# A change to a kernel

A Trainium2 kernel in raw Bass. Each change is traced through the code before it is run; then its result is given, and at the end why.

## The inputs

From the reference program:

~~~python
D_MODEL = 1024
BATCH = 1
SEQ = 512
DEPTH = 2
DEC_BATCH = 8
DEC_SEQ = 1
PAST_LEN = 2048
PAGE_SIZE = 128
N_MIXERS = 2
NSA_HEADS = 16
NSA_KV_HEADS = 4
HEAD_DIM = 64
NSA_GROUP = NSA_HEADS // NSA_KV_HEADS
NSA_Q = NSA_HEADS * HEAD_DIM
NSA_KV = NSA_KV_HEADS * HEAD_DIM
NSA_IN = NSA_Q + 6 * NSA_KV + 3 * NSA_HEADS
BLOCK = 64
TOP_BLOCKS = 16
N_LOCAL_BLOCKS = 2
WINDOW = 512
QUERY_BLOCK = 16
FORCE_SCORE = 1e4
HGRN_HEADS = 8
HGRN_DK = D_MODEL // HGRN_HEADS
HGRN_DV = D_MODEL // HGRN_HEADS
HGRN_CHUNK = 64
N_BUCKETS = 32
MAX_DISTANCE = 1024
D_FF = ((8 * D_MODEL + 3 * 256 - 1) // (3 * 256)) * 256
N_NSA = (DEPTH + 1) // 2
N_HGRN = DEPTH // 2
kernel_name = "nsa_hgrn2_hybrid_step"
_drawn_inputs = setup_inputs
def setup_inputs(seed: int = 0) -> dict:
    key = jax.random.key(seed)
    ks = jax.random.split(key, 24)
    n_pages = PAST_LEN // PAGE_SIZE
    n_used = DEC_BATCH * n_pages
    pool = n_used + (n_used + 3) // 4
    win_buf = min(WINDOW, PAST_LEN)
    nrm = jax.random.normal
    f32 = jnp.float32
    page_table = jax.random.permutation(ks[0], pool)[:n_used].reshape(DEC_BATCH, n_pages).astype(jnp.int32)
    return {
        "x_prompt": nrm(ks[1], (BATCH, SEQ, D_MODEL), f32),
        "x_sample": nrm(ks[2], (DEC_BATCH, DEC_SEQ, D_MODEL), f32),
        "cache_cmp_kv": nrm(ks[3], (N_NSA, pool, PAGE_SIZE, 2, NSA_KV_HEADS, HEAD_DIM), f32),
        "cache_slc_kv": nrm(ks[4], (N_NSA, pool, PAGE_SIZE, 2, NSA_KV_HEADS, HEAD_DIM), f32),
        "state_win_kv": nrm(ks[5], (N_NSA, DEC_BATCH, win_buf, 2, NSA_KV_HEADS, HEAD_DIM), f32),
        "state_hgrn": 0.5 * nrm(ks[6], (N_HGRN, DEC_BATCH, HGRN_HEADS, HGRN_DK, HGRN_DV), f32),
        "page_table": page_table,
        "norm_w": 1.0 + 0.05 * nrm(ks[7], (DEPTH, 4, D_MODEL), f32),
        "nsa_w_in": nrm(ks[8], (N_NSA, D_MODEL, NSA_IN), f32) * D_MODEL ** -0.5,
        "nsa_w_out": nrm(ks[9], (N_NSA, NSA_Q, D_MODEL), f32) * NSA_Q ** -0.5,
        "nsa_cmp_pe": 0.1 * nrm(ks[10], (N_NSA, 2, BLOCK, HEAD_DIM), f32),
        "nsa_cmp_w1": nrm(ks[11], (N_NSA, 2, BLOCK * HEAD_DIM, HEAD_DIM), f32) * (BLOCK * HEAD_DIM) ** -0.5,
        "nsa_cmp_w2": nrm(ks[12], (N_NSA, 2, HEAD_DIM, HEAD_DIM), f32) * HEAD_DIM ** -0.5,
        "rel_bias": 0.5 * nrm(ks[13], (N_BUCKETS, NSA_HEADS), f32),
        "hgrn_w_in": nrm(ks[14], (N_HGRN, D_MODEL, 4 * D_MODEL), f32) * D_MODEL ** -0.5,
        "hgrn_w_out": nrm(ks[15], (N_HGRN, D_MODEL, D_MODEL), f32) * D_MODEL ** -0.5,
        "hgrn_norm_w": 1.0 + 0.05 * nrm(ks[16], (N_HGRN, HGRN_DV), f32),
        "hgrn_lb_logits": nrm(ks[17], (DEPTH, HGRN_HEADS * HGRN_DK), f32),
        "ffn_w_gu": nrm(ks[18], (DEPTH, D_MODEL, 2 * D_FF), f32) * D_MODEL ** -0.5,
        "ffn_w_down": nrm(ks[19], (DEPTH, D_FF, D_MODEL), f32) * D_FF ** -0.5,
    }
def setup_inputs(seed=0):
    import zlib
    import numpy as np
    out = dict(_drawn_inputs(seed))
    spreads = {}
    factors = {}
    for name, (base, spread) in spreads.items():
        noise = np.random.default_rng([zlib.crc32(name.encode()), seed]).standard_normal(out[name].shape)
        drawn = base * np.exp(spread * noise) if base else spread * noise
        out[name] = __import__('jax').numpy.asarray(drawn.astype(out[name].dtype))
    for name, factor in factors.items():
        out[name] = (out[name] * factor).astype(out[name].dtype)
    return out
~~~

## The kernel

This version passes the check below. Parts that the changes do not touch are left out, as marked.

~~~python
import math
from contextlib import ExitStack
import numpy as np
import concourse.bass as bass
from concourse import mybir
F32 = mybir.dt.float32
F32R = mybir.dt.float32r
I32 = mybir.dt.int32
ALU = mybir.AluOpType
ACT = mybir.ActivationFunctionType
AX = mybir.AxisListType.X
P = 128
D_MODEL = 1024
KC = D_MODEL // P
SEQ = 512
NB = 8
# ... lines 17 to 19 left out
PAST = 2048
PAGES = PAST // P
POOL = 160
HEADS, KVH, HD = 16, 4, 64
# ... lines 24 to 28 left out
WIN = 512
# ... lines 30 to 60 left out
class Core:
    def __init__(self, nc, ctx):
        self.nc = nc
        sb = lambda n, s, d=F32: ctx.enter_context(nc.sbuf_tensor(n, s, d))
        sem = lambda n: ctx.enter_context(nc.semaphore(n))
# ... lines 66 to 80 left out
def pairs(ap):
# ... lines 82 to 104 left out
def linear(c, name, w, n_units, subs, kcs, src, evac, nxt, scale=None, beside=None, norm=None, early=None, late=None, work=None, unrolled=False, first=None, start=0, opening=None, behind=None):
    nc = c.nc
    tiles = n_units * subs
# ... lines 108 to 111 left out
    with ExitStack() as ctx:
        ps = first.ps if first is not None else \
            [ctx.enter_context(nc.psum_tensor(f"{name}_ps{j}", [P, 2, 512], F32)) for j in range(per)]
        if work is not None:
            work.use_banks(ps[2:4])
        wh, wl = first.ws if first is not None else \
            [ctx.enter_context(nc.sbuf_tensor(f"{name}_w_{n}", [P, 2, kcs * P], F32R)) for n in ("hi", "lo")]
        if cut_here:
            xh, xl = [ctx.enter_context(nc.sbuf_tensor(f"{name}_x_{n}", [P, kcs, T], F32R)) for n in ("hi", "lo")]
            x_hi, x_lo = [nc.alloc_semaphore(f"{name}_x_{n}_cut") for n in ("hi", "lo")]
# ... lines 122 to 125 left out
        if norm is not None:
            summed, inverse, rooted, scaled, squared, added, own_done = [nc.alloc_semaphore(f"{name}_{n}") for n in
# ... lines 128 to 189 left out
        def _(sp):
# ... lines 191 to 228 left out
        def _(act):
            def cut(i, s):
                act.wait_ge(c.loaded[s], i * 16 + 16 * base_load[s])
                slot_free(act, i, s)
                act.activation(wh[:, s % 2, 0:kcs * P], c.ring[:, s, 0:kcs * P], ACT.Copy).then_inc(c.hi_cut[s], 1)
            def cut_source():
                if post is not None:
                    root(1)
                for k in range(kcs):
# ... lines 238 to 241 left out
                    act.activation(xh[:, k, :], src[:, k, :], ACT.Copy,
                                   scale=1.0 if scale is None else scale[:, k:k + 1]).then_inc(x_hi, 1)
# ... lines 244 to 259 left out
        def _(dve):
# ... lines 261 to 280 left out
            def inverse_mean(sums):
                own.link(dve.tensor_scalar(pairs(c.rstd[:, :]), sums[:, :, 0:TH], 1.0 / D_MODEL, EPS, ALU.mult, ALU.add))
                dve.reciprocal(c.rstd[:, :], c.rstd[:, :]).then_inc(inverse, 1)
            def update(k):
# ... lines 285 to 288 left out
                if k % 2 == 0:
                    dve.wait_ge(scaled, k + 1)
                    dve.tensor_tensor(src[:, k, :], src[:, k, :], y[:, 0, :], ALU.add).then_inc(x_new[0], 1)
# ... lines 292 to 314 left out
        def _(pool):
            if opening is not None:
                opening.gpsimd(pool)
            if post is not None:
                for k in range(1, kcs, 2):
                    pool.wait_ge(scaled, k + 1)
                    pool.tensor_tensor(src[:, k, :], src[:, k, :], y[:, 1, :], ALU.add).then_inc(x_new[1], 1)
# ... lines 322 to 326 left out
        def _(pe):
# ... lines 328 to 399 left out
def evac_swiglu(c, Hh, Hl, a_t, g_t, sems):
    a_act, made, used = sems
    base_free = list(c.freed)
    def evac(eng, ps, j, i, ready):
        if j is None:
            if eng is c.nc.gpsimd:
                for m in range(2):
                    eng.sem_inc(used[m], 1)
# ... lines 408 to 431 left out
class Crossing:
    def __init__(self, c, name, Y, post_w, scale, xs, bank, sq, ssq, by_pool):
        sem = lambda n: c.nc.alloc_semaphore(f"{name}_{n}")
        self.c, self.Y, self.post_w, self.scale, self.xs = c, Y, post_w, scale, xs
        self.bank, self.sq, self.ssq, self.by_pool = bank, sq, ssq, by_pool
# ... lines 437 to 442 left out
    def add(self, pool, x, total, new):
        pool.wait_ge(self.squared, x + 1)
        pool.wait_ge(self.added, x + 1)
        pool.tensor_tensor(total, total, new, ALU.add).then_inc(self.added, 1)
# ... lines 447 to 450 left out
    def mean(self, dve, own, h):
        r = self.c.rstd[:, COLS[h]]
        own.link(dve.tensor_scalar(r, self.bank[:, h, 0:TH], 1.0 / D_MODEL, EPS, ALU.mult, ALU.add))
        dve.reciprocal(r, r).then_inc(self.inverse, 1)
# ... lines 455 to 474 left out
    def cut(self, act, h, k):
        t = COLS[h]
        act.wait_ge(self.x_new, h * KC + k + 1)
        act.activation(self.xs[0][:, k, t], self.c.X[:, k, t], ACT.Copy, scale=self.scale[:, k:k + 1]).then_inc(self.x_hi, 1)
# ... lines 479 to 488 left out
    def gather(self, pool, k):
        pool.wait_ge(self.x_squared, k + 1)
        total = self.ssq[:, COLS[0]]
        if k == 1:
            pool.wait_ge(self.summed, 1)
            pool.tensor_tensor(total, self.sq[:, 0, :], self.sq[:, 1, :], ALU.add).then_inc(self.x_added, 2)
        else:
            pool.wait_ge(self.x_added, k)
            pool.tensor_tensor(total, total, self.sq[:, k % 2, :], ALU.add).then_inc(self.x_added, 1)
# ... lines 498 to 507 left out
class Layer:
# ... lines 509 to 511 left out
    def __init__(self, c, name, w, nxt, post_w, scale, hidden, xs, ws, sq, ssq, ps, x_ready=None, out=None):
        nc = c.nc
        sem = lambda n: nc.alloc_semaphore(f"{name}_{n}")
# ... lines 515 to 599 left out
    def scalar(self, act):
        c, ps, Y, mid, end = self.c, self.ps, self.c.XW, self.mid, self.end
        def cut(n, slot, at=None, kcs=KC):
# ... lines 603 to 607 left out
            act.activation(self.w_hi[slot][:, 0:kcs * P], c.ring[:, s, 0:kcs * P], ACT.Copy).then_inc(c.hi_cut[s], 1)
        def out(n, half=None):
# ... lines 610 to 619 left out
            act.activation(y, src, ACT.Copy).then_inc(self.half_out if first else c.psum_free[j], 1)
        def down_out(u, half=None):
# ... lines 622 to 627 left out
            act.activation(y, src, ACT.Copy).then_inc(self.down_half_out if first else c.psum_free[j], 1)
        head, tail = slice(0, 2 * P), slice(2 * P, KC * P)
        act.wait_ge(c.loaded[0], 16 * self.loads[0])
        act.activation(self.w_hi[0][:, head], c.ring[:, 0, head], ACT.Copy).then_inc(self.first_hi, 1)
        for k in range(KC):
            act.activation(self.source[0][:, k, :], Y[:, k, :], ACT.Copy).then_inc(self.s_hi, 1)
            if k == 1:
                act.activation(self.w_hi[0][:, tail], c.ring[:, 0, tail], ACT.Copy).then_inc(c.hi_cut[0], 1)
# ... lines 636 to 706 left out
    def vector(self, dve):
# ... lines 708 to 710 left out
        def cut(n, slot, at=None, kcs=KC):
# ... lines 712 to 762 left out
        dve.reciprocal(c.rstd[:, :], c.rstd[:, :]).then_inc(mid.inverse, 1)
# ... lines 764 to 811 left out
    def gpsimd(self, pool):
        c, mid, end, ssq = self.c, self.mid, self.end, self.mid.ssq
        def mixed(n, half=None):
# ... lines 815 to 874 left out
        def gate_up(bank, slot, halves=(0, 1), first=None, each=None):
# ... lines 876 to 976 left out
CHUNKS = ((0, 16), (1, 16), (2, 11), (3, 11), (0, 10), (1, 16), (3, 16), (2, 11), (0, 11), (1, 10))
# ... lines 978 to 980 left out
    return sum(n for _, n in CHUNKS[:g])
# ... lines 982 to 985 left out
class Attention:
    def __init__(self, c, ctx, HT, kcT, vcS, arena):
# ... lines 988 to 993 left out
        self.T_bias = carve(self.rows_c, NB * 4 * P, 2, 2, SEQ)
        self.Vtok = carve(self.rows_c, NB * 4 * P + 4 * SEQ, TILES, 4 * P)
        self.qz = carve(HT[:, CK_U:CK_U + 4, :].rearrange("p u t -> p (u t)"), 0, 512)
        self.gT = sb("gT", [P, TILES, 48])
# ... lines 998 to 1000 left out
        self.bias = sb("sample_bias", [P, PAST + WIN + NBLK + 1])
# ... lines 1002 to 1005 left out
        self.bias_in = [nc.alloc_semaphore(f"bias_tiles{x}_loaded") for x in range(2)]
def load_bias_tiles(eng, d, at, u):
    src = bass.AP(d["bias_skew"].tensor, P - 1 + 2 * u * SKEW, [[HEADS * SKEW - 1, P], [SKEW, 2], [1, SEQ]])
    eng.dma_start(at.T_bias[:, u % 2], src).then_inc(at.bias_in[u % 2], 16)
class Opening:
    def __init__(self, c, d, tabs, oh, R, loaded, small, row_out):
        nc = c.nc
        sem = lambda n: nc.alloc_semaphore(f"opening_{n}")
# ... lines 1014 to 1036 left out
    def gpsimd(self, pool):
        c = self.c
        pool.memset(c.ones[:, :], 1.0).then_inc(self.ones_made, 1)
        for s in range(RING - 1):
            pool.sem_inc(c.psum_free[s], 1)
# ... lines 1042 to 1048 left out
    def rows(self, eng, bank):
# ... lines 1050 to 1059 left out
def compress(c, d, at, tabs, first_in, ring_in, w1, w1_in, kcBD, v_rep, skew_out, kv_saved):
# ... lines 1061 to 1065 left out
    with ExitStack() as ctx:
        sem = lambda n: nc.alloc_semaphore(f"cmp_{n}")
# ... lines 1068 to 1086 left out
        rows_in = [[sem(f"rows{s}_loaded_by_{q}") for s in range(4)] for q in ("sp", "pool")]
        chunk_done = [sem(f"rows{s}_products") for s in range(4)]
# ... lines 1089 to 1096 left out
        far_biased, far_out = sem("sample_bias"), sem("sample_bias_copied")
        scores, shifted, expd, probs, turned, turned_out, bd_done = [sem(n) for n in
# ... lines 1099 to 1102 left out
        rows = lambda g: flat[CHUNKS[g][0]].rearrange("p (g n) -> p g n", n=512)
# ... lines 1104 to 1123 left out
        def _(sp):
# ... lines 1125 to 1133 left out
            sp.dma_start(at.bias[0:N_BUCKETS + 1, :], d["onehot_sample"]).then_inc(far_onehots, 16)
# ... lines 1135 to 1142 left out
            sp.dma_start(at.slots[2], d["win_kv"][WIN_BANKS - 1]).then_inc(at.slot_in[2], 16)
# ... lines 1144 to 1153 left out
        def _(pool):
# ... lines 1155 to 1157 left out
        def _(pe):
            def chunk(g):
# ... lines 1160 to 1166 left out
                for t in range(TP):
                    for kv in range(2):
                        col = kv * 256 + t * 8
# ... lines 1170 to 1202 left out
            def turn_scores():
                pe.wait_ge(bias_out, 1)
                pe.wait_ge(tok_out, 2)
                for r in range(2):
# ... lines 1207 to 1209 left out
                    mm.then_inc(scores, 1)
# ... lines 1211 to 1253 left out
            mm.then_inc(turned, 1)
# ... lines 1255 to 1267 left out
        def _(act):
# ... lines 1269 to 1278 left out
            act.activation(pe_w[:, 0:1], b[1][:, PR:PR + 1], ACT.Copy).then_inc(pe_out, 1)
# ... lines 1280 to 1287 left out
            for r in range(2):
                act.wait_ge(score_rows, r + 1)
                act.activation(score_row[:, r, :], b[r][:, :], ACT.Copy).then_inc(score_rows_out, 1)
            act.wait_ge(shifted, 1)
            act.activation(S, S, ACT.Exp).then_inc(expd, 1)
            def far(j):
                first, n = FAR[j]
                act.wait_ge(far_biased, j + 1)
                act.activation(at.bias[:, first:first + n], b[4 + j % 2][:, 0:n], ACT.Copy).then_inc(far_out, 1)
# ... lines 1297 to 1304 left out
        def _(dve):
# ... lines 1306 to 1320 left out
            dve.sem_inc(pairs_ready, 1)
            dve.wait_ge(gates_turned, 1)
            dve.tensor_copy(at.gT[:, :, :], b[3][:, 0:192].rearrange("p (i n) -> p i n", i=TILES)).then_inc(gates_out, 1)
# ... lines 1324 to 1333 left out
            dve.sem_inc(bias_out, 1)
# ... lines 1335 to 1340 left out
            dve.sem_inc(kc_ready, 1)
            dve.wait_ge(second, 2)
            own.link(dve.tensor_copy(v_rep[:, :], b[1][:, 0:P]))
            dve.sem_inc(v_copied, 1)
# ... lines 1345 to 1351 left out
            for r in range(2):
                cols = slice(4 * r, 4 * r + 4)
                dve.wait_ge(scores, r + 1)
# ... lines 1355 to 1363 left out
            for g2 in range(2):
                dve.tensor_tensor(at.BDv[:, :, g2, :],
                                  v_rep[:, g2 * HD:(g2 + 1) * HD].unsqueeze(1).broadcast_to([P, 8, HD]),
                                  mask.rearrange("p (c g) -> p c g", g=2)[:, :, g2].unsqueeze(2)
                                  .broadcast_to([P, 8, HD]), ALU.mult).then_inc(bd_done, 1)
            dve.wait_ge(expd, 1)
# ... lines 1370 to 1372 left out
            own.link(dve.tensor_tensor(sm.rearrange("p (i h) -> p i h", i=TILES),
                                       sm.rearrange("p (i h) -> p i h", i=TILES), at.gT[:, :, 0:16], ALU.mult))
            dve.tensor_tensor(S, S, wide(sm), ALU.mult).then_inc(probs, 1)
            dve.wait_ge(turned, 1)
            dve.tensor_copy(at.PT[:, :], b[3][:, :]).then_inc(turned_out, 1)
            dve.wait_ge(kv_saved, 16 * GATE_U)
            own.link(dve.memset(at.qz, 0.0))
            for par in range(2):
                for g in range(GP):
                    for g2 in range(2):
                        rows_g = slice(g2 * HD, (g2 + 1) * HD)
                        first = par * 80 + g * 40 + g2
                        own(dve.tensor_scalar(at.qz[rows_g].rearrange("p (q x) -> p q x", q=4)[:, :, first:first + 7:2],
                                              c.XW[rows_g, g * REP:(g + 1) * REP, SEQ + par:T:2].rearrange("p r q -> p q r"),
                                              HD ** -0.5, None, ALU.mult))
            dve.wait_ge(second, 3)
            own(dve.tensor_copy(at.kcT[:, :], b[0][:, :]))
# ... lines 1390 to 1407 stand in the diff
    NI = 2 * HEADS // 2
    STEPS = 3 * NI
# ... lines 1410 to 1415 stand in the diff
        arena, ring = at.arena, at.ring_flat
        free = HT[:, CK_U:CK_U + 4, :].rearrange("p u t -> p (u t)")
        Sb = [[carve(arena, 4160 + (h * 2 + j) * SEQ, SEQ) for j in range(2)] for h in range(2)]
        E = [[carve(arena, 6208 + (h * 4 + j) * SEQ, SEQ) for j in range(4)] for h in range(2)]
        ET = [[carve(arena, 10304 + (h * 3 + j) * SEQ, SEQ) for j in range(3)] for h in range(2)]
        nm, rs, sc = [carve(arena, 13376 + j * 8 * NI, 8 * NI) for j in range(3)]
        qz, acc_w, O = at.qz, carve(free, 512, 512), carve(free, 1024, 2, 2 * P)
        cmpO, par_ident = carve(free, 1536, 2 * P), carve(free, 1792, 2, P)
        acc_s = HT[:, GATE_U, 0:512]
        Ss, Es = [[carve(ring, 4096 + (j * 2 + k) * P, P) for k in range(2)] for j in range(2)]
        Pcmp, gsum, bmaskT = carve(ring, 4608, 2, P), carve(ring, 4864, P), ring[0:NB, 4992:4992 + P]
        Sc, pc, pcg = [carve(ring, 5120 + j * NBLK, NBLK) for j in range(3)]
        score, drop = [carve(ring, 5216 + j * (NBLK + 1), NBLK + 1) for j in range(2)]
        bmask, top = carve(ring, 5290, NB), carve(ring, 5300, 8)
# ... lines 1430 to 1439 stand in the diff
        weighted, turned, turned_out, mixed = [[sem(f"{n}{h}") for h in range(2)] for n in
            ("weighted", "turned", "turned_out", "mixed")]
        merged, const_in = sem("merged"), sem("constants_loaded")
        blocks_scored, blocks_shifted, blocks_exp, blocks_ready, imp_made, imp_read, selected = [sem(f"blocks_{n}") for n in
            ("scored", "shifted", "exp", "probs", "importance", "importance_read", "selected")]
        s_scored, s_biased, s_exp, s_mixed, s_added, s_done, s_turned, s_own = [sem(f"sample_{n}") for n in
            ("scored", "biased", "exp", "mixed", "added", "summed", "turned", "chain")]
        k_patched, v_patched = sem("window_k_patched"), sem("window_v_patched")
        win_out = [sem(f"window_out{n}") for n in range(WIN_BANKS)]
        block = ctx.enter_context(nc.Block())
        def of(s):
            u, br, b = s // 6, s // 3 % 2, s % 3
            return u, br, STEP_TILES[b]
        def first_unit(s):
            return 8 * (s // 3) + (0, 4, 6)[s % 3]
        def units(s, h):
            _, _, tiles = of(s)
            k, col = first_unit(s) + h * len(tiles), 0
            for x, i in enumerate(tiles):
                w = (i + 1) * P
                yield k + x, i, col, w
# ... lines 1461 to 1467 stand in the diff
        window_of = lambda n: (n + WIN_BANKS - 1) % WIN_BANKS
        bias_at = lambda n: PAST + window_of(n) * P if n < WIN_BANKS else (n - WIN_BANKS) * P
        mixes_to = lambda n: order.index(TURN[n]) + 1
        def loads(n):
            return sum(16 if m < WIN_BANKS else 16 * NB for m in range(n + 1) if slot_of(m) == slot_of(n))
        @block.sync
        def _(sp):
            def load_bank(n):
                x = slot_of(n)
                if n < WIN_BANKS:
                    sp.dma_start(at.slots[x], d["win_kv"][window_of(n)]).then_inc(at.slot_in[x], 16)
                    return
                at_page = [b * PAGES + n - WIN_BANKS for b in range(NB)]
                pages = [sp.value_load(c.pages[0:1, j:j + 1], min_val=0, max_val=POOL - 1) for j in at_page]
                sp.wait_ge(s_mixed, mixes_to(n - SLOTS))
                if n - SLOTS < WIN_BANKS:
# ... lines 1484 to 1496 left out
            for n in range(WIN_BANKS):
                save_window(n)
            for n in range(WIN_BANKS, BANKS):
                load_bank(n)
            sp.wait_ge(s_mixed, BANKS + 1)
            for s in range(RING):
                load_tile(sp, c, d["nsa_w_out"], s, s, KC)
            sp.dma_start(c.X[:, :, :], d["x"]).then_inc(c.x_in, 16)
            for n in range(WIN_BANKS):
                sp.wait_ge(win_out[n], 16)
        @block.tensor
# ... lines 1508 to 1515 stand in the diff
                        mm = pe.matmul(score_bank(s, h)[:, col:col + w], c.XW[rows, u, i * P:(i + 1) * P],
                                       HT[rows, SK_U + 4 * br + u // REP, 0:w], start=True, stop=True)
                    mm.then_inc(scored, 1)
            def turn(s):
                n = bank_of.get(s)
                for h in range(2):
                    pe.wait_ge(weighted[h], s + 1)
                    if s:
                        pe.wait_ge(turned_out[h], s)
                    for j in range(width(s) // P):
                        mm = pe.transpose(ps_t[h][:, j * P:(j + 1) * P], E[h][s % 4][:, j * P:(j + 1) * P], c.ident[:, :])
                    if n is not None and h == 0:
                        pe.wait_ge(s_exp, n + 1)
                        mm = pe.transpose(ps_t[0][:, 3 * P:4 * P], Es[n % 2], c.ident[:, :])
                    if s == BLOCKS_TURN:
                        pe.wait_ge(blocks_ready, 2)
                        mm = pe.transpose(ps_t[h][:, 3 * P:4 * P], Pcmp[:, h], c.ident[:, :])
                    mm.then_inc(turned[h], 1)
            def mix(s):
                u, br, tiles = of(s)
                if s % 6 == 0:
                    if u:
                        pe.wait_ge(merged, u)
                    pe.matmul(ps_o[:, :], at.BDv[:, u].rearrange("p g n -> p (g n)"), at.PT[:, :], start=True, stop=False,
                              skip_group_check=True)
                for h in range(2):
                    pe.wait_ge(turned_out[h], s + 1)
                if s in bank_of:
                    sample_mix(bank_of[s], s)
                if s == BLOCKS_TURN:
                    blocks_mix(s)
                v = at.Vtok[:, :, :].rearrange("p j (b n) -> p j b n", b=2)[:, :, br]
                vcol = u // REP * P
                col = 0
                for i in tiles:
                    for j in range(i + 1):
                        for h in range(2):
                            mm = pe.matmul(ps_o[h * HD:(h + 1) * HD, i * P:(i + 1) * P],
                                           v[:, j, vcol + h * HD:vcol + (h + 1) * HD],
                                           ET[h][s % 3][:, col + j * P:col + (j + 1) * P], start=False,
                                           stop=s % 6 == 5 and j == i, skip_group_check=True)
                            if i == tiles[-1] and j == i:
                                mm.then_inc(mixed[h], 1)
                    col += (i + 1) * P
            def sample_products(out, n_cols, key):
                for par in range(2):
                    for g in range(GP):
                        for q in range(4):
                            first = q * P + par * 64 + g * 32
# ... lines 1565 to 1577 stand in the diff
                    pe.wait_ge(s_added, e)
                else:
                    pe.wait_ge(imp_read, 1)
            def sample_mix(n, s):
                values_free(s)
                if n == 0:
                    pe.wait_ge(v_patched, 16)
                for par in range(2):
                    for q in range(4):
                        mm = pe.matmul(ps_v[32 * q:32 * q + 32, par * 2 * P:(par + 1) * 2 * P],
                                       ET[0][s % 3][:, 3 * P + 32 * q:3 * P + 32 * q + 32], values(n, 2 * q + par),
                                       start=True, stop=True, skip_group_check=True)
                mm.then_inc(s_mixed, 1)
            def blocks_mix(s):
                values_free(s)
                for par in range(2):
                    pe.matmul(ps_v[:, 0:2 * P], ET[par][s % 3][:, 3 * P:4 * P],
                              at.vcS[:, :].rearrange("p (g x n) -> p x g n", g=GP, x=2)[:, par], start=par == 0, stop=par == 1,
                              skip_group_check=True)
                pe.matmul(ps_v[:, 2 * P:4 * P], bmaskT, at.Vnew[:, 0:2 * P], start=True, stop=True, skip_group_check=True)\
                  .then_inc(s_mixed, 1)
            def blocks_scores():
                sample_products(ps_v, NBLK, lambda b, g: at.kcT[:, b * PAGES * 4:(b + 1) * PAGES * 4]
# ... lines 1601 to 1665 stand in the diff
            pool.dma_start(at.slots[slot_of(0)][P - 1:P, :, 2 * P:4 * P], at.Vnew[:, 2 * P:4 * P]).then_inc(v_patched, 16)
            for s in range(STEPS):
                pool.wait_ge(scale_ready, s + 1)
                for h in range(2):
                    for k, i, col, w in units(s, h):
                        ins = pool.tensor_scalar(E[h][s % 4][:, col:col + w], E[h][s % 4][:, col:col + w], sc[:, k:k + 1], None,
                                                 ALU.mult)
                    ins.then_inc(weighted[h], 1)
# ... lines 1674 to 1680 stand in the diff
                if n == WIN_BANKS:
                    dve.wait_ge(selected, DROP_PARTS)
# ... lines 1683 to 1689 stand in the diff
                dve.wait_ge(s_mixed, e + 1)
                win = n < WIN_BANKS
                acc, l = (acc_w, total[:, 0:1]) if win else (acc_s, total[:, 1:2])
                dve.wait_ge(s_exp, n + 1)
                if n == 0:
                    own(dve.tensor_copy(l, rows_sum[:, 0:1]))
                    dve.tensor_copy(acc, ps_v[:, :]).then_inc(s_added, 1)
                else:
# ... lines 1698 to 1700 left out
                    own(dve.scalar_tensor_tensor(l, l, fade[:, n:n + 1], rows_sum[:, n:n + 1], ALU.mult, ALU.add))
                    dve.scalar_tensor_tensor(acc, acc, fade[:, n:n + 1], ps_v[:, :], ALU.mult, ALU.add).then_inc(s_added, 1)
# ... lines 1703 to 1709 left out
            def blocks_first():
                col = PAST + WIN
# ... lines 1712 to 1716 left out
            def blocks_second():
                dve.wait_ge(const_in, 64)
                dve.wait_ge(blocks_exp, 1)
                own.link(dve.reciprocal(cmp_sum[:, :], cmp_sum[:, :]))
                dve.tensor_scalar(pc, pc, cmp_sum[:, :], None, ALU.mult).then_inc(blocks_ready, 1)
                dve.wait_ge(blocks_ready, 1)
                own.link(dve.tensor_scalar(pcg, pc, at.gates[:, 0:1], None, ALU.mult))
                for par in range(2):
                    own(dve.tensor_tensor(Pcmp[:, par].rearrange("p (b n) -> p b n", b=NB),
                                          pcg[:, par:NBLK:2].unsqueeze(1).broadcast_to([P, NB, PAGES]),
                                          bmask.unsqueeze(2).broadcast_to([P, NB, PAGES]), ALU.mult))
                own.wait()
                dve.sem_inc(blocks_ready, 1)
# ... lines 1730 to 1739 left out
            def drop_blocks(part):
                n = NBLK // DROP_PARTS
                blocks = slice(part * n, (part + 1) * n)
                far = at.bias[:, 0:PAST].rearrange("p (n t) -> p n t", t=BLOCK)[:, blocks]
                dve.tensor_tensor(far, far, drop[:, blocks].unsqueeze(2).broadcast_to([P, n, BLOCK]), ALU.add)\
                   .then_inc(selected, 1)
            def patch_window():
                n = 0
# ... lines 1748 to 1801 stand in the diff
            for j, r in ((0, 2), (1, 1)):
                own(dve.tensor_tensor(total[:, j:j + 1], total[:, j:j + 1], at.gates[:, r:r + 1], ALU.mult))
            own.wait()
            own.link(dve.tensor_scalar(O.rearrange("p a n -> p (a n)"), acc_w, total[:, 0:1], None, ALU.mult))
            own.link(dve.scalar_tensor_tensor(O.rearrange("p a n -> p (a n)"), acc_s, total[:, 1:2],
                                              O.rearrange("p a n -> p (a n)"), ALU.mult, ALU.add))
            dve.tensor_tensor(O, O, cmpO.unsqueeze(1).broadcast_to([P, 2, 2 * P]), ALU.add).then_inc(s_done, 1)
            dve.wait_ge(s_turned, 1)
            for g2 in range(2):
                rows = slice(g2 * HD, (g2 + 1) * HD)
# ... lines 1812 to 1818 stand in the diff
        c.loads[s] += 1
class Recurrence:
    def __init__(self, c, ctx, d, gate, onw):
        nc = c.nc
        sb = lambda n, s, t=F32: ctx.enter_context(nc.sbuf_tensor(f"rec_{n}", s, t))
        sem = lambda n: nc.alloc_semaphore(f"rec_{n}")
        sems = lambda n: [sem(f"{n}{j}") for j in range(7)]
# ... lines 1826 to 1869 left out
        self.B0, self.B1, self.turns, self.O = [b[:, j, :] for b in pairs_of_banks for j in range(2)]
# ... lines 1871 to 1880 left out
        at = SEQ - 2 * SEQ // m
# ... lines 1882 to 1885 left out
    def evac(self, eng, ps, j, i, ready):
# ... lines 1887 to 1901 left out
        eng.tensor_tensor(pairs(dst), ps[j][:, :, 0:TH], pairs(c.rstd[:, :]), ALU.mult).then_inc(c.psum_free[j], 1)
# ... lines 1903 to 1938 left out
    def scalar(self, act, n):
# ... lines 1940 to 1942 left out
        if n == 1:
            act.wait_ge(self.lb_shifted, 1)
            act.activation(self.lg[:, :, :], self.lg[:, :, :], ACT.Exp).then_inc(self.lb_exp, 1)
        if phase == 0:
            if 0 <= hb < HH:
# ... lines 1948 to 1950 left out
                act.activation(self.vt[hb % 2][:, :], self.turns, ACT.Copy).then_inc(self.v_out, 1)
            if 0 <= hc < HH:
# ... lines 1953 to 1974 left out
                act.activation(self.kt[:, :], self.turns, ACT.Copy).then_inc(self.ke_out, 1)
# ... lines 1976 to 1979 left out
        if phase == 2:
# ... lines 1981 to 1993 left out
            if 0 <= hc < HH:
                act.wait_ge(self.out_made, hc + 1)
                act.activation(c.XW[:, hc, 0:SEQ], self.O, ACT.Copy).then_inc(self.out_copied, 1)
# ... lines 1997 to 2019 left out
        if n == 32:
# ... lines 2021 to 2023 left out
            act.activation(self.rms_parts[0][:, :], self.rms[:, :], ACT.Copy).then_inc(self.rms_hi, 1)
# ... lines 2025 to 2028 left out
    def pick_rows(self, act, h):
        act.wait_ge(self.s_out_made, h + 1)
        act.activation(self.c.XW[:, h, SEQ:T], self.turns[:, 2 * P:4 * P:32], ACT.Copy).then_inc(self.s_out_copied, 1)
# ... lines 2032 to 2154 left out
    def vector(self, dve, n):
# ... lines 2156 to 2161 left out
        if n == 32:
# ... lines 2163 to 2165 left out
            dve.reciprocal(r, r).then_inc(self.inverse, 1)
# ... lines 2167 to 2182 left out
        if phase == 1:
            if period < HH:
# ... lines 2185 to 2188 left out
                dve.tensor_scalar(f[:, 0:SEQ], f[:, 0:SEQ], om, lb, ALU.mult, ALU.add).then_inc(self.f_made, 1)
# ... lines 2190 to 2225 left out
        if phase == 2:
            self.raise_queries(dve, hb, 4)
            if 0 <= hc < HH:
# ... lines 2229 to 2235 left out
                dve.tensor_tensor(self.state[x][:, :, :], self.state[x][:, :, :], vb[:, :, :], ALU.add).then_inc(self.stepped, 1)
# ... lines 2237 to 2244 left out
        bank, K = (self.B0, self.B1)[x // 4], self.K[h % 2]
# ... lines 2246 to 2281 left out
        period, at = tile // HEAD_TILES, 2 * (tile % HEAD_TILES) + second
# ... lines 2283 to 2364 left out
def program(nc, d):
    with ExitStack() as top:
        c = Core(nc, top)
        c.pages = top.enter_context(nc.sbuf_tensor("pages", [1, NB * PAGES], I32))
        onw = top.enter_context(nc.sbuf_tensor("hgrn_norm_w", [P, 1], F32))
        loaded = top.enter_context(nc.semaphore("setup_loaded"))
        c.x_in = top.enter_context(nc.semaphore("x_reloaded"))
        c.XW = top.enter_context(nc.sbuf_tensor("mixer_out", [P, KC, T], F32))
        def layer(i, ctx, banks, w_mix, nxt, scale, x_ready=None, out=None):
# ... lines 2374 to 2382 left out
        with ExitStack() as nsa:
# ... lines 2384 to 2399 left out
            def spread_bias(sp, part):
# ... lines 2401 to 2403 left out
                sp.dma_start(d["bias_skew"][:, part * n:(part + 1) * n],
                             bass.AP(d["bias_scratch"].tensor, part * n * 1024, [[0, P], [1024, n], [1, SKEW]])).then_inc(skew_out, 16)
# ... lines 2406 to 2425 left out
            def store_last(sp, slot):
                pages, tiles = (((0, 2), (18, 19)), ((2, 3), (13, 14, 15)), ((5, 3), (16,)), ((8, 3), (17,)))[slot]
# ... lines 2428 to 2433 left out
            with nc.sbuf_tensor("nsa_in_sq", [P, 2, T], F32) as sq:
# ... lines 2435 to 2572 left out
~~~

## The check

Each version is built for the chip and then run in the instruction-level simulator with its race detector on. The run must end, and the outputs must be finite and agree with the reference within bounds. A version can fail by a data race, a semaphore race, a deadlock, NaN or inf, wrong values, a read of memory that it has not written, or a refusal by the build. The simulator fills memory that was never written with NaN and refuses most reads of bytes that still belong to an earlier tile.

## Change 1, to the kernel above

~~~diff
--- before.py
+++ after.py
@@ -1390,18 +1390,20 @@
             dve.wait_ge(second, 4)
             own.link(dve.tensor_copy(at.vcS[:, :], b[1][:, :]))
 STEP_TILES = ((0, 1), (2,), (3,))
-LAG_T, LAG_O = 3, 4
+PAIRS = 3 * HEADS // 2
 WIN_BANKS, SLC_BANKS = WIN // P, PAST // P
 BANKS = WIN_BANKS + SLC_BANKS
 BLOCKS_TURN = 4
 SLOTS = 4
 DROP_PARTS = 4
 def bank_turns():
-    turns = [0, 1, 3, 6]
-    for k in range(SLC_BANKS):
-        t = max(turns[-1] + 1, int(9 + 2.45 * k))
-        turns.append(t + (t % 3 == 2))
-    return turns
+    return [0, 1, 3, 6, 9, 12, 15, 16, 19, 21, 24, 27, 28, 31, 33, 36, 39, 40, 43, 45]
+def score_pairs(turns):
+    pairs = []
+    for t in reversed(turns):
+        p = (t + 1) // 2
+        pairs.append(min(p, pairs[-1] - 1) if pairs else p)
+    return pairs[::-1]
 def attention(c, d, at):
     nc = c.nc
     HT = at.HT
@@ -1410,6 +1412,7 @@
     TURN = bank_turns()
     bank_of = {t: n for n, t in enumerate(TURN)}
     order = sorted(TURN + [BLOCKS_TURN])
+    scored_in = {p: n for n, p in enumerate(score_pairs(TURN))}
     with ExitStack() as ctx:
         sem = lambda n: nc.alloc_semaphore(f"pa_{n}")
         sb = lambda n, s: ctx.enter_context(nc.sbuf_tensor(f"pa_{n}", s, F32))
@@ -1430,10 +1433,9 @@
         rows_nm, rows_sum, fade = [sb(f"sample_{n}", [P, BANKS]) for n in ("neg_max", "sums", "fade")]
         new_nm, cmp_nm, cmp_sum, weight = [sb(f"sample_{n}", [P, 1]) for n in ("new_neg_max", "cmp_neg_max", "cmp_sum", "weight")]
         total = sb("sample_total", [P, 2])
-        ps_s = [ctx.enter_context(nc.psum_tensor(f"pa_s{j}", [P, 512], F32)) for j in range(3)]
+        ps_s = [ctx.enter_context(nc.psum_tensor(f"pa_s{j}", [P, 512], F32)) for j in range(4)]
         ps_t = [ctx.enter_context(nc.psum_tensor(f"pa_t{h}", [P, 512], F32)) for h in range(2)]
         ps_o = ctx.enter_context(nc.psum_tensor("pa_o", [P, 512], F32))
-        ps_q = ctx.enter_context(nc.psum_tensor("pa_sample_scores", [P, 512], F32))
         ps_v = ctx.enter_context(nc.psum_tensor("pa_sample_values", [P, 512], F32))
         scored, biased, expd, inverted, scale_ready, waited = [sem(n) for n in
             ("scores", "biased", "exp", "inverse_sums", "scale_ready", "waited")]
@@ -1461,7 +1463,10 @@
                 col += w
         def width(s):
             return sum((i + 1) * P for i in of(s)[2])
-        score_bank = lambda s, h: ps_s[(2 * s + h) % 3]
+        score_bank = lambda s, h: ps_s[(2 * s + h) % 4]
+        beside_step = lambda p: 2 * p + 1 if (2 * p + 1) % 3 != 2 else 2 * p
+        sample_bank = lambda p: score_bank(beside_step(p), 0)[:, 3 * P:4 * P]
+        sample_of_step = {beside_step(p): n for p, n in scored_in.items()}
         slot_of = lambda n: (n + 2) % SLOTS
         keys = lambda n, b, g: at.slots[slot_of(n)][:, b, g * P:(g + 1) * P]
         values = lambda n, b: at.slots[slot_of(n)][:, b, 2 * P:4 * P]
@@ -1508,8 +1513,10 @@
         def _(pe):
             def scores(s):
                 u, br, tiles = of(s)
-                if s:
-                    pe.wait_ge(biased, first_unit(s - 1) + len(of(s - 1)[2]))
+                if s >= 2:
+                    pe.wait_ge(biased, first_unit(s - 1))
+                if s - 2 in sample_of_step:
+                    pe.wait_ge(s_biased, sample_of_step[s - 2] + 1)
                 for h in range(2):
                     rows = slice(h * HD, (h + 1) * HD)
                     for _, i, col, w in units(s, h):
@@ -1565,13 +1572,11 @@
                             mm = pe.matmul(out[32 * q:32 * q + 32, 0:n_cols], qz[:, first:first + 32], key(2 * q + par, g),
                                            start=par == 0 and g == 0, stop=par == 1 and g == 1, skip_group_check=True)
                 return mm
-            def sample_scores(n):
+            def sample_scores(n, out):
                 pe.wait_ge(at.slot_in[slot_of(n)], loads(n))
                 if n == 0:
                     pe.wait_ge(k_patched, 1)
-                if n:
-                    pe.wait_ge(s_biased, n)
-                sample_products(ps_q, P, lambda b, g: keys(n, b, g)).then_inc(s_scored, 1)
+                sample_products(out, P, lambda b, g: keys(n, b, g)).then_inc(s_scored, 1)
             def values_free(s):
                 e = order.index(s)
                 if e:
@@ -1601,65 +1606,76 @@
                                 .rearrange("p (n x) -> p n x", x=4)[:, :, 2 * g:2 * g + 2])
                 sample_products(ps_v[:, NBLK:NBLK + 1], 1, lambda b, g: HT[:, SK_U + g, SEQ + b:SEQ + b + 1])\
                     .then_inc(blocks_scored, 1)
-            for s in range(STEPS + LAG_O):
-                if s < STEPS:
-                    scores(s)
-                if s == 0:
+            for p in range(PAIRS + 2):
+                for s in (2 * p, 2 * p + 1):
+                    if s < STEPS:
+                        scores(s)
+                if p == 0:
                     blocks_scores()
-                if s == 3:
+                if p == 1:
                     pe.wait_ge(const_in, 64)
                     pe.wait_ge(blocks_ready, 1)
                     pe.matmul(ps_v[:, 64:64 + NBLK], gsum, pc, start=True, stop=True).then_inc(imp_made, 1)
-                if 0 <= s - LAG_T < STEPS:
-                    turn(s - LAG_T)
-                if s - 1 in bank_of:
-                    sample_scores(bank_of[s - 1])
-                if s >= LAG_O:
-                    mix(s - LAG_O)
+                if p >= 2:
+                    turn(2 * p - 3)
+                    mix(2 * p - 4)
+                if p in scored_in:
+                    sample_scores(scored_in[p], sample_bank(p))
+                if p >= 2:
+                    mix(2 * p - 3)
+                if p >= 1 and 2 * p - 2 < STEPS:
+                    turn(2 * p - 2)
             pe.wait_ge(s_done, 1)
             for g in range(GP):
                 for par in range(2):
-                    mm = pe.matmul(ps_q[:, g * P:(g + 1) * P], O[:, par, g * P:(g + 1) * P], par_ident[:, par, :],
+                    mm = pe.matmul(ps_s[0][:, g * P:(g + 1) * P], O[:, par, g * P:(g + 1) * P], par_ident[:, par, :],
                                    start=par == 0, stop=par == 1)
             mm.then_inc(s_turned, 1)
         @block.scalar
         def _(act):
-            for s in range(STEPS + LAG_O + 1):
-                m = s - LAG_O
-                if m > 0 and m % 6 == 0:
+            def exponentials(s, h):
+                for k, i, col, w in units(s, h):
+                    act.wait_ge(biased, k + 1)
+                    act.activation(E[h][s % 4][:, col:col + w], Sb[h][s % 2][:, col:col + w], ACT.Exp,
+                                   bias=nm[:, k:k + 1], scale=-1.0, accum_out=rs[:, k:k + 1]).then_inc(expd, 1)
+            def turned_copy(t):
+                w = 512 if t == BLOCKS_TURN else width(t)
+                act.wait_ge(turned[1], t + 1)
+                if t >= 3:
+                    act.wait_ge(mixed[1], t - 2)
+                act.activation(ET[1][t % 3][:, 0:w], ps_t[1][:, 0:w], ACT.Copy).then_inc(turned_out[1], 1)
+            def sample_exponentials(n):
+                act.wait_ge(s_biased, n + 1)
+                if n:
+                    before = rows_nm[:, n - 1:n] if n != WIN_BANKS else new_nm[:, :]
+                    act.activation(fade[:, n:n + 1], before, ACT.Exp, bias=rows_nm[:, n:n + 1], scale=-1.0)
+                if n >= 2:
+                    act.wait_ge(turned[0], TURN[n - 2] + 1)
+                act.activation(Es[n % 2], Ss[n % 2], ACT.Exp, bias=rows_nm[:, n:n + 1], scale=-1.0,
+                               accum_out=rows_sum[:, n:n + 1]).then_inc(s_exp, 1)
+            for p in range(PAIRS + 3):
+                if 0 <= 2 * p - 4 < STEPS:
+                    turned_copy(2 * p - 4)
+                if (2 * p - 4) % 6 == 2 and 2 * p - 4 > 2:
+                    m = 2 * p - 6
                     act.wait_ge(mixed[1], m)
                     act.activation(c.XW[:, m // 6 - 1, 0:SEQ], ps_o[:, :], ACT.Copy).then_inc(merged, 1)
-                if s % 6 == 1 and s // 6 + 1 < 8:
-                    act.wait_ge(biased, first_unit(s - 1))
-                    load_bias_tiles(act, d, at, s // 6 + 1)
-                if s < STEPS:
+                if 2 * p < STEPS:
+                    exponentials(2 * p, 0)
+                if 1 <= 2 * p - 3 < STEPS:
+                    turned_copy(2 * p - 3)
+                if 2 * p < STEPS:
+                    exponentials(2 * p, 1)
                     for h in range(2):
-                        if s >= 4:
-                            act.wait_ge(turned[h], s - 3)
-                        for k, i, col, w in units(s, h):
-                            act.wait_ge(biased, k + 1)
-                            act.activation(E[h][s % 4][:, col:col + w], Sb[h][s % 2][:, col:col + w], ACT.Exp,
-                                           bias=nm[:, k:k + 1], scale=-1.0, accum_out=rs[:, k:k + 1]).then_inc(expd, 1)
-                t = s - LAG_T
-                if 0 <= t < STEPS:
-                    w = 512 if t == BLOCKS_TURN else width(t)
-                    act.wait_ge(turned[1], t + 1)
-                    if t >= 3:
-                        act.wait_ge(mixed[1], t - 2)
-                    act.activation(ET[1][t % 3][:, 0:w], ps_t[1][:, 0:w], ACT.Copy).then_inc(turned_out[1], 1)
-                if s == 1:
+                        exponentials(2 * p + 1, h)
+                    for s in (2 * p, 2 * p + 1):
+                        if s % 6 == 1 and s // 6 + 1 < 8:
+                            load_bias_tiles(act, d, at, s // 6 + 1)
+                if p == 0:
                     act.wait_ge(blocks_shifted, 1)
                     act.activation(pc, Sc, ACT.Exp, bias=cmp_nm[:, :], scale=-1.0, accum_out=cmp_sum[:, :]).then_inc(blocks_exp, 1)
-                if s - 2 in bank_of:
-                    n = bank_of[s - 2]
-                    act.wait_ge(s_biased, n + 1)
-                    if n:
-                        before = rows_nm[:, n - 1:n] if n != WIN_BANKS else new_nm[:, :]
-                        act.activation(fade[:, n:n + 1], before, ACT.Exp, bias=rows_nm[:, n:n + 1], scale=-1.0)
-                    if n >= 2:
-                        act.wait_ge(turned[0], TURN[n - 2] + 1)
-                    act.activation(Es[n % 2], Ss[n % 2], ACT.Exp, bias=rows_nm[:, n:n + 1], scale=-1.0,
-                                   accum_out=rows_sum[:, n:n + 1]).then_inc(s_exp, 1)
+                if p in scored_in:
+                    sample_exponentials(scored_in[p])
         @block.gpsimd
         def _(pool):
             pool.wait_ge(at.slot_in[slot_of(0)], loads(0))
@@ -1674,7 +1690,7 @@
         @block.vector
         def _(dve):
             own = Seq(dve, s_own)
-            def sample_bias(n):
+            def sample_bias(n, p):
                 dve.wait_ge(s_scored, n + 1)
                 if n >= 2:
                     dve.wait_ge(s_exp, n - 1)
@@ -1683,7 +1699,7 @@
                 start = 3e38 if n == 0 else new_nm[:, :] if n == WIN_BANKS else rows_nm[:, n - 1:n]
                 if n:
                     dve.wait_ge(s_biased, n)
-                dve.tensor_tensor_reduce(Ss[n % 2], ps_q[:, 0:P], at.bias[:, bias_at(n):bias_at(n) + P], -1.0, start,
+                dve.tensor_tensor_reduce(Ss[n % 2], sample_bank(p), at.bias[:, bias_at(n):bias_at(n) + P], -1.0, start,
                                          ALU.add, ALU.min, rows_nm[:, n:n + 1]).then_inc(s_biased, 1)
             def add(n, s):
                 e = order.index(s)
@@ -1748,54 +1764,67 @@
                 dve.wait_ge(at.slot_in[slot_of(n)], loads(n))
                 dve.tensor_copy(at.slots[slot_of(n)][:, :, 0:2 * P].rearrange("p b (g t) -> p b g t", g=GP)[:, :, :, P - 1],
                                 HT[:, WK_U:WK_U + 2, SEQ:T].rearrange("p g b -> p b g")).then_inc(k_patched, 1)
-            for s in range(STEPS + LAG_O + 1):
-                if s < STEPS:
-                    u, br, _ = of(s)
-                    if s % 6 == 0:
-                        dve.wait_ge(at.bias_in[u % 2], 16 * (u // 2 + 1))
-                    for h in range(2):
-                        dve.wait_ge(scored, 2 * s + h + 1)
-                        if s >= 2:
-                            dve.wait_ge(expd, first_unit(s - 2) + (h + 1) * len(of(s - 2)[2]))
-                        for k, i, col, w in units(s, h):
-                            dve.sem_inc(waited, 1)
-                            dve.tensor_tensor_reduce(Sb[h][s % 2][:, col:col + w], score_bank(s, h)[:, col:col + w],
-                                                     at.T_bias[:, u % 2, h, SEQ - w:SEQ], -(HD ** -0.5), 3e38, ALU.add, ALU.min,
-                                                     nm[:, k:k + 1]).then_inc(biased, 1)
-                t = s - 1
-                if 0 <= t < STEPS:
-                    u, br, tiles = of(t)
-                    k, n = first_unit(t), len(tiles)
-                    dve.wait_ge(expd, k + 2 * n)
-                    dve.reciprocal(sc[:, k:k + 2 * n], rs[:, k:k + 2 * n]).then_inc(inverted, 1)
-                    g = at.gT[:, tiles[0]:tiles[0] + n, 16 * (br + 1) + 2 * u:16 * (br + 1) + 2 * u + 2].rearrange("p i g -> p g i")
-                    o = sc[:, k:k + 2 * n].rearrange("p (g i) -> p g i", g=2)
-                    dve.wait_ge(inverted, t + 1)
-                    dve.tensor_tensor(o, o, g, ALU.mult).then_inc(scale_ready, 1)
-                t = s - LAG_O - 1
+            def bias_scores(s):
+                u = of(s)[0]
+                if s % 6 == 0:
+                    dve.wait_ge(at.bias_in[u % 2], 16 * (u // 2 + 1))
+                for h in range(2):
+                    dve.wait_ge(scored, 2 * s + h + 1)
+                    if s >= 2:
+                        dve.wait_ge(expd, first_unit(s - 2) + (h + 1) * len(of(s - 2)[2]))
+                    for k, i, col, w in units(s, h):
+                        dve.sem_inc(waited, 1)
+                        dve.tensor_tensor_reduce(Sb[h][s % 2][:, col:col + w], score_bank(s, h)[:, col:col + w],
+                                                 at.T_bias[:, u % 2, h, SEQ - w:SEQ], -(HD ** -0.5), 3e38, ALU.add, ALU.min,
+                                                 nm[:, k:k + 1]).then_inc(biased, 1)
+            def scales(t):
+                u, br, tiles = of(t)
+                k, n = first_unit(t), len(tiles)
+                dve.wait_ge(expd, k + 2 * n)
+                dve.reciprocal(sc[:, k:k + 2 * n], rs[:, k:k + 2 * n]).then_inc(inverted, 1)
+                g = at.gT[:, tiles[0]:tiles[0] + n, 16 * (br + 1) + 2 * u:16 * (br + 1) + 2 * u + 2].rearrange("p i g -> p g i")
+                o = sc[:, k:k + 2 * n].rearrange("p (g i) -> p g i", g=2)
+                dve.wait_ge(inverted, t + 1)
+                dve.tensor_tensor(o, o, g, ALU.mult).then_inc(scale_ready, 1)
+            def add_step(t):
                 if t in bank_of:
                     add(bank_of[t], t)
                 if t == BLOCKS_TURN:
                     add_blocks(t)
-                t = s - LAG_T
-                if 0 <= t < STEPS:
-                    w = 512 if t in bank_of or t == BLOCKS_TURN else width(t)
-                    dve.wait_ge(turned[0], t + 1)
-                    if t >= 3:
-                        dve.wait_ge(mixed[0], t - 2)
-                    dve.tensor_copy(ET[0][t % 3][:, 0:w], ps_t[0][:, 0:w]).then_inc(turned_out[0], 1)
-                if s == 0:
+            def turned_copy(t):
+                w = 512 if t in bank_of or t == BLOCKS_TURN else width(t)
+                dve.wait_ge(turned[0], t + 1)
+                if t >= 3:
+                    dve.wait_ge(mixed[0], t - 2)
+                dve.tensor_copy(ET[0][t % 3][:, 0:w], ps_t[0][:, 0:w]).then_inc(turned_out[0], 1)
+            for p in range(PAIRS + 3):
+                if 0 <= 2 * p - 4 < STEPS:
+                    turned_copy(2 * p - 4)
+                if p == 1:
+                    blocks_second()
+                if 2 * p < STEPS:
+                    bias_scores(2 * p)
+                    bias_scores(2 * p + 1)
+                if p == 0:
                     blocks_first()
-                if s == 2:
-                    blocks_second()
-                if s == 3:
+                    patch_window()
+                if p == 2:
                     blocks_third()
-                if 4 <= s < 4 + DROP_PARTS:
-                    drop_blocks(s - 4)
-                if s == 0:
-                    patch_window()
-                if s - 1 in bank_of:
-                    sample_bias(bank_of[s - 1])
+                if 1 <= 2 * p - 3 < STEPS:
+                    turned_copy(2 * p - 3)
+                if 2 * p < STEPS:
+                    scales(2 * p)
+                if 0 <= 2 * p - 4 < STEPS:
+                    add_step(2 * p - 4)
+                if p in scored_in:
+                    sample_bias(scored_in[p], p)
+                if 2 * p < STEPS:
+                    scales(2 * p + 1)
+                if 0 <= 2 * p - 3 < STEPS:
+                    add_step(2 * p - 3)
+                if p == 2:
+                    for part in range(DROP_PARTS):
+                        drop_blocks(part)
             dve.wait_ge(s_added, BANKS + 1)
             own.wait()
             own.link(dve.reciprocal(total[:, :], total[:, :]))
@@ -1812,7 +1841,7 @@
                 for g in range(GP):
                     first = g * 8 + g2
                     own(dve.tensor_copy(c.XW[rows, g * REP:(g + 1) * REP, SEQ:T],
-                                        ps_q[rows, g * P:(g + 1) * P].rearrange("p (b h) -> p b h", b=NB)[:, :, first:first + 7:2]
+                                        ps_s[0][rows, g * P:(g + 1) * P].rearrange("p (b h) -> p b h", b=NB)[:, :, first:first + 7:2]
                                         .rearrange("p b r -> p r b")))
             own.wait()
     for s in range(RING):
~~~

### Trace

1. The diff, in order.
- Constants: `LAG_T`, `LAG_O` go and `PAIRS = 3 * HEADS // 2` comes. `bank_turns` becomes a fixed list, and `score_pairs` and `scored_in` are new.
- PSUM: `ps_s` grows from 3 to 4 banks and `ps_q` goes, so the total stays at 4+2+1+1 = 8.
- Mapping: `score_bank` is modulo 4, and `sample_bank` uses columns 384:512 of a score bank.
- `scores`: the waits are now on `biased` for s-2 and on `s_biased`. `sample_scores` loses its `s_biased` wait and takes `out`.
- PE loop: it now goes by pairs. The final turn uses `ps_s[0]`.
- ACT loop: by pairs. The `merged` copy is re-timed, and the waits on `turned[h]` and on `biased` (bias load) are removed.
- DVE: `sample_bias(n, p)` reads `sample_bank(p)`, the loop goes by pairs, and the last copies read `ps_s[0]`.

2. Counts. `NI` is 16, `STEPS` is 48 and `PAIRS` is 24. `TURN` has 20 entries and `BANKS` is 4+16 = 20. Residues modulo 3 in `TURN` are only 0 and 1, so each sample step has width 384 and leaves columns 384:512 of `ps_t[0]` free. `BLOCKS_TURN` 4 is not in the list. Running `score_pairs` backwards gives pairs 0,1,2,3,5,6,7,8,10,11,12,13,14,16,17,18,19,20,22,23, all distinct.

3. Is each bank scored before it is turned? An odd t is turned at p=(t+3)/2 and scored no later than (t+1)/2. An even t is turned at (t+2)/2 and scored no later than t/2. Both are one pair early, so `pe.wait_ge(s_exp, n + 1)` can be met as far as issue order goes.

4. Score banks. Even steps use 0 and 1, odd steps 2 and 3. `scores(s)` waits `biased` >= `first_unit(s - 1)`, which counts every unit through s-2, the previous user of those banks. At s=4 that is first_unit(3)=8. The sample piece is protected by `if s - 2 in sample_of_step: pe.wait_ge(s_biased, ...)`. The old scores are therefore read before the rewrite.

5. Can the sample products collide with a DVE read of the same bank? At p=1 `beside_step` is 3, so the output is `score_bank(3, 0)`, bank 2, columns 384:512. PE has issued `scores(3)`, waited `blocks_ready` >= 1 and issued the importance product. DVE increments that semaphore inside `blocks_second()`, before `bias_scores(2)` and `bias_scores(3)`. No printed wait on PE covers `biased` for step 3, so PE may write bank 2 while DVE reads its columns 0:384. The Trainium skill's PSUM page says a TensorE write and a VectorE read on one bank and quadrant collide even at disjoint columns. At p=0 `k_patched` orders the pair, because `patch_window()` follows `bias_scores(1)`. This is a possible fault whose meeting depends on timing.

6. Removed `turned[h]` wait before E is rewritten. `exponentials(2p, h)` writes slot 2p%4, last turned as step 2p-4. ACT has just run `turned_copy(2 * p - 4)`, which waits `turned[1]` >= 2p-3. In `turn`, h=0 is issued before h=1, and the TensorE page states that matmuls complete in program order, so both heads are covered. For 2p+1, `turned_copy(2 * p - 3)` waits `turned[1]` >= 2p-2. At s=4 and s=5 these copies are of steps 0 and 1. The slot is free.

7. Removed `biased` wait before `load_bias_tiles`. The load for u+1 at s=6u+1 overwrites the buffer of u-1, last read at step 6u-1. ACT has already waited `biased` through step s in `exponentials(2 * p + 1, h)`, a later DVE step. Closed by `act.wait_ge(biased, k + 1)`.

8. The `merged` handshake, PE side. `mix(s)` with s%6==0 and u>0 does `pe.wait_ge(merged, u)`. The first is `mix(6)`, u=1. It stands in `mix(2 * p - 4)` with 2p-4=6, so p=5. The PE order at p=5 is scores(10), scores(11), turn(7), mix(6), then `sample_scores(4)`, mix(7), turn(8).

9. ACT side. The condition is `(2 * p - 4) % 6 == 2 and 2 * p - 4 > 2`. Values of 2p-4 for p=0..6 are -4,-2,0,2,4,6,8. The value -4 has residue 2 but fails >2, and 2 fails >2. The first true one is 8, at p=6, with m=2p-6=6. Only there does ACT do `act.wait_ge(mixed[1], 6)` and copy `ps_o` with `merged` +1.

10. What does ACT need before reaching that copy? At p=6 the first statement is `turned_copy(2 * p - 4)` = turned_copy(8), which does `act.wait_ge(turned[1], 9)`. The ninth increment of `turned[1]` comes from `turn(8)`. PE issues it at 2p-2=8, p=5, as the last item of that pair, after mix(6).

11. Could another line release either side? `merged` is incremented only by that activation in the printed code. `turned[1]` is incremented only in `turn`, in order of s, and turn(7) brings it to 8. So PE stands at mix(6) waiting for `merged` >= 1, while ACT stands at turned_copy(8) waiting for `turned[1]` >= 9, which lies behind mix(6). Each needs the other, on every schedule.

12. Do both reach this point? For p=2..4 the calls turn(1..6) and mix(0..5) have their inputs: `weighted` comes from `scales` one pair earlier, and `turned_out` from the copies at the same pair. mix(0) needs `imp_read`, whose likely giver `blocks_third()` runs at DVE p=2 (its body is left out). Its predecessor bias_scores(5) needs `expd` of step 3 from ACT p=1. mix(4) at p=4 needs the probabilities of `blocks_second`, run at p=1. No earlier cycle appears.

13. The tail of the same condition. ACT's loop ends at p=26, where 2p-4=48 has residue 0. The last copy would be m=42 at p=24; m=48 would need p=27. `XW[:, 7, 0:SEQ]` would thus never be written from `ps_o`, a second fault behind the hang.

14. Remaining places. Slot reuse: bank 4 is scored at p=5 and needs bank 0 mixed at TURN 0, p=2, before it. `Es` at n=7, p=8, waits for turn(12) at p=7. `drop_blocks` at p=2 precedes `sample_bias(4)` at p=5. The final `ps_s[0]` writes follow `s_done`, which DVE raises after all its bias reads. These hold.

15. Weighing. The bank overlap of step 5 depends on timing. The cycle of steps 8 to 11 is certain and leaves `merged` at 0 with TensorE in mix(6) and ScalarE in turned_copy(8). The missing last copy is never reached. The forecast is a deadlock.

Verdict before the run: it deadlocks (chance of passing: 2 in 100).

### Result

The version failed with a data race.

~~~text
PsumBankConflict: PSUM bank conflict (core 0): DVE READ(pa_s2) and the earlier PE WRITE(pa_s2) both use PSUM bank 2, partitions 0-31, and nothing orders them: the earlier instruction is PE instruction #1875 and engine DVE is only synchronized with PE instructions through #1859.
Prior Instruction I-6242 :  PE Matmult out=[dt.float32@pa_s2_set+384:[[512, 32], [1, 128]]] in=[dt.float32@arena_set+640:[[16384, 128], [1, 128]], dt.float32@HT_set+96:[[6760, 128], [1, 32]]] start_tensor_calc=False stop_tensor_calc=True tile_size=(128, 32) tile_position=(0, 0) 
Current Instruction I-8642 : DVE TENSOR_TENSOR_REDUCE_ADD_MIN out=[dt.float32@arena_set+4672:[[16384, 128], [1, 128]], dt.float32@arena_set+13384:[[16384, 128], [1, 1]]] in=[dt.float32@pa_s2_set:[[512, 128], [1, 128]], dt.float32@kv_slot_set+4480:[[8192, 128], [1, 128]], 300000000000000000000000000000000000000, -0.125] isa_opcode=174 verify=True op_name=TENSOR_TENSOR_REDUCE_ADD_MIN rd1_en=True subdim=0 shape=CustomDveShape.TTSS imm2=0.0 row=1 perf_max=0 stateful=False 
~~~

## Trying a fix

Step 5 found it: nm offset 13384 is unit 8, step 3 head 0; PE #1875 writes `pa_s2`+384. TensorE must wait for that head's `biased` count before any `sample_scores`. The `merged` copy must move to residue 0, curing steps 8 to 11 and 13.

~~~diff
--- before.py
+++ after.py
@@ -1621,4 +1621,6 @@
                     mix(2 * p - 4)
                 if p in scored_in:
+                    beside = beside_step(p)
+                    pe.wait_ge(biased, first_unit(beside) + len(of(beside)[2]))
                     sample_scores(scored_in[p], sample_bank(p))
                 if p >= 2:
@@ -1657,6 +1659,6 @@
                 if 0 <= 2 * p - 4 < STEPS:
                     turned_copy(2 * p - 4)
-                if (2 * p - 4) % 6 == 2 and 2 * p - 4 > 2:
-                    m = 2 * p - 6
+                if (2 * p - 4) % 6 == 0 and 2 * p - 4 > 0:
+                    m = 2 * p - 4
                     act.wait_ge(mixed[1], m)
                     act.activation(c.XW[:, m // 6 - 1, 0:SEQ], ps_o[:, :], ACT.Copy).then_inc(merged, 1)
~~~

The sample bank is read for step scores only by head 0, so the new count orders every such read before the product. DVE reaches that bias in pair p before it needs the sample. ACT copies `ps_o` at p=5, 8, up to 26, after `mixed[1]` 6 to 48, and TensorE's `mix(6)` at p=5 is released. All eight units are copied. The remaining risk is an ordering in the left-out bodies; a pass is likely. Chance of passing: 84 in 100.

The patched version passed the check.

The run confirms that the race is gone and that no deadlock hides behind it; the patched version was not run on a chip. Both hunks are cures, though neither was tested alone. What is given up is the overlap of the sample products with that pair's bias reads up to and including head 0's of that bank. At p=0 the new wait adds no order, since `k_patched` already gives it. The wait could equally stand inside `sample_scores`.

## Why change 1 failed

The Trainium skill's PSUM page decides the case: disjoint columns of one bank and quadrant still collide. Before the change the products had their own bank, `ps_q`. On a chip an overlap raises `PSUM_COLLISION` and can corrupt the read. The second rule is that the copy answering a `merged` wait must not need anything that TensorE issues after that wait. The old loop copied at m = 6 before the turned copies and sample exponentials of its trip.

The trace in hindsight. Step 15 ranks the faults wrongly. Step 5 had named the exact pair, but step 15 said "The bank overlap of step 5 depends on timing" and put the cycle first. Whether the accesses meet on a chip depends on timing, but the message's test is "nothing orders them". The race is at p=1 and the cycle at p=5, so the program order already in steps 5 and 8 gave the ranking.

The deadlock follows from the code but was not reached in the failing run. Steps 11 and 15 put ScalarE in the wrong place, though. At the end of p=5 it already waits in `sample_exponentials(4)` for `s_biased` 5, which needs `sample_scores(4)`, and PE issues that only after `mix(6)`. ScalarE therefore never reaches `turned_copy(8)`. The patched version lacks the cycle: it copies m=6 at p=5, after `turned_copy(6)`, whose `turn(6)` PE issued at p=4, as it did `mix(5)`. The missing m=48 copy of step 13 is also made, at p=26.

Step 12 slips slightly: `scales` runs one pair earlier only for `turn(2 * p - 2)`. For `turn(2 * p - 3)` it runs two pairs earlier.

To carry over. When one engine's output moves into spare columns of a PSUM bank that another engine still reads or writes in the same quadrant, look for waits that order the two accesses, directly or through other instructions. Under this race detector an unordered pair at an early trip ranks ahead of a certain deadlock at a later one.
